# A change to a kernel

A Trainium2 kernel in raw Bass. Each change is traced through the code before it is run; then its result is given, and at the end why.

## The inputs

From the reference program:

~~~python
D_MODEL = 1024
BATCH = 1
SEQ = 512
DEPTH = 2
CHUNK = 64
N_EVEN = (DEPTH + 1) // 2
N_ODD = DEPTH // 2
LRU_WIDTH = 512
LRU_BLOCKS = 8
LRU_BLOCK = LRU_WIDTH // LRU_BLOCKS
LRU_CONV = 4
LRU_C = 8.0
SB_HEADS = 8
SB_HEAD_DIM = 64
SB_WIDTH = SB_HEADS * SB_HEAD_DIM
SB_QBLOCK = 128
EVEN_IN = 2 * LRU_WIDTH + 3 * SB_WIDTH
EVEN_MIX = LRU_WIDTH + SB_WIDTH
SW_HEADS = 16
SW_KV_HEADS = 4
SW_GROUPS = SW_HEADS // SW_KV_HEADS
SW_HEAD_DIM = 64
SW_WINDOW = 128
SW_WINDOW_CHUNKS = SW_WINDOW // CHUNK
ODD_IN = (SW_HEADS + 2 * SW_KV_HEADS) * SW_HEAD_DIM
ROPE_THETA = 10000.0
D_FF = 2816
FFN_CONV = 3
RMS_EPS = 1e-6
kernel_name = "hybrid_rglru_stickbreak_swa_convffn"
~~~

The reference program's inputs, by name, type and shape:

~~~text
x: float32 [1, 512, 1024]
positions: int32 [1, 512]
even_w_in: float32 [1, 1024, 2560]
even_conv_w: float32 [1, 4, 512]
even_conv_b: float32 [1, 512]
lru_w_a: float32 [1, 8, 64, 64]
lru_b_a: float32 [1, 8, 64]
lru_w_x: float32 [1, 8, 64, 64]
lru_b_x: float32 [1, 8, 64]
lru_lambda: float32 [1, 512]
even_w_out: float32 [1, 1024, 1024]
odd_w_qkv: float32 [1, 1024, 1536]
odd_sinks: float32 [1, 16]
odd_w_o: float32 [1, 1024, 1024]
ffn_w_up: float32 [2, 1024, 5632]
ffn_conv_w: float32 [2, 3, 5632]
ffn_conv_b: float32 [2, 5632]
ffn_w_down: float32 [2, 2816, 1024]
norm_mix_pre: float32 [2, 1024]
norm_mix_post: float32 [2, 1024]
norm_ffn_pre: float32 [2, 1024]
norm_ffn_post: float32 [2, 1024]
~~~

## The kernel

This version passes the check below. Parts that the changes do not touch are left out, as marked.

~~~python
from contextlib import ExitStack
import numpy as np
import concourse.bass as bass
from concourse import mybir
F32 = mybir.dt.float32
F32R = mybir.dt.float32r
BF16 = mybir.dt.bfloat16
I32 = mybir.dt.int32
ALU = mybir.AluOpType
ACT = mybir.ActivationFunctionType
AX = mybir.AxisListType
P = 128
T = 512
D = 1024
DT = D // P
TT = T // P
# ... lines 17 to 29 left out
UK = 8
# ... lines 31 to 33 left out
N_IN, N_OUT, N_UP, N_DOWN, N_QKV = 10, 4, FT, 4 * len(DOWN_K), 6
U_IN = 0
U_OUT = [N_IN, 0]
U_UP = [U_OUT[0] + N_OUT, 0]
U_DOWN = [U_UP[0] + N_UP, 0]
U_QKV = U_DOWN[0] + N_DOWN
U_OUT[1] = U_QKV + N_QKV
U_UP[1] = U_OUT[1] + N_OUT
U_DOWN[1] = U_UP[1] + N_UP
N_UNITS = U_DOWN[1] + N_DOWN
# ... lines 44 to 50 left out
def group_of(u):
    shift = 0
    for layer in range(2):
        if u >= U_DOWN[layer] + N_DOWN:
            shift += G_SHIFT
        elif u >= U_DOWN[layer]:
            return U_DOWN[layer] - shift + (u - U_DOWN[layer]) // len(DOWN_K)
# ... lines 58 to 66 left out
SHIFTED = {2, 7, U_UP[0] + 1, U_QKV, U_QKV + 1, U_QKV + 2, U_UP[1] + 1, *(U_DOWN[0] + 9 + c for c in range(3))}
# ... lines 68 to 76 left out
def pre_sums(p):
    return (DT - 1) * p
# ... lines 79 to 93 left out
    return 16 * sum(slot(v) == slot(u) for v in range(2, u + 1))
def build(nc, io, out):
    es = ExitStack()
    def sem(name):
        return es.enter_context(nc.semaphore(name))
    base = (nc.sbuf_base + 31) // 32 * 32
    where = [base]
    def at(name, shape, dt, offset):
        return nc.alloc_sbuf_tensor_at(name, shape, dt, offset=offset)
    def size(shape, dt):
        n = 2 if dt == BF16 else 4
        for s in shape[1:]:
            n *= s
        return (n + 31) // 32 * 32
    def begin_at(r):
        where[0] += (r - where[0]) % 512
    def place(name, shape, dt):
        t = at(name, shape, dt, where[0])
        where[0] += size(shape, dt)
        return t
    w_raw, w_lo, w_hi = [], [], []
    for s in range(RING):
        w_lo.append(at(f"w_lo{s}", [P, UK, 2, P], F32R, where[0]))
# ... lines 117 to 122 stand in the diff
    hx_hi = place("hx_hi", [P, DT, T], F32R)
    hx_lo_f32 = at("hx_lo_f32", [P, DT, T], F32, where[0])
    hx_lo = place("hx_lo", [P, DT, T], F32R)
    const = place("const", [P, 2 * P + 2], F32)
    ident, ones = (const[:, P * i:P * i + P] for i in range(2))
    inv_freq, rope_sign = const[:, 2 * P:2 * P + 1], const[:, 2 * P + 1:2 * P + 2]
    nearest = place("nearest", [P, T], F32)
    vec = place("vec", [P, V_ROWS0 + 2 * V_ROWSF], F32)
    nlam = place("nlam", [P, LT], F32)
    plam = place("plam", [P, LT], F32)
    narrow = place("narrow", [P, 10, 8], F32)
    std = place("std", [P, TT], F32)
    rcol = place("rcol", [P, TT], F32)
    sink = place("sink", [P, 8], F32)
    nsink = place("nsink", [P, 8], F32)
    sink_row = place("sink_row", [P, 16], F32)
    rbc = place("rbc", [P, T], F32)
    tables_at = where[0]
    cos_t = place("cos_t", [P, T], F32)
    sin_t = place("sin_t", [P, T], F32)
    sumsq_at = where[0]
    sumsq = place("sumsq", [P, T], F32)
    tmp0 = where[0]
# ... lines 146 to 150 left out
    g0 = where[0]
    big0 = g0 + 320
    g_hi = place("g_hi", [P, FT, T], F32R)
    g_lo = place("g_lo", [P, FT, T], F32R)
    where[0] += big0 - g0
    assert where[0] <= nc.sbuf_usable_end, (where[0], nc.sbuf_usable_end)
    sq = [at(f"sq{b}", [P, T], F32, tmp0 + (0, 2, 3)[b] * T * 4) for b in range(3)]
    diag = at("diag", [P, TT, P], F32, tmp0 + T * 4)
    class big:
        at_ = big0
    def inbig(name, shape, dt):
        t = at(name, shape, dt, big.at_)
        big.at_ += size(shape, dt)
        assert big.at_ <= where[0], name
        return t
    SPAN = sum(T - P * j for j in range(TT))
    ROWS_AT = {3: 0, 2: T, 0: 2 * T - P, 1: 2 * T}
    KEYS_AT = {j: ROWS_AT[TT - 1 - j] for j in range(TT)}
    yb_hi = inbig("yb_hi", [P, LT, T], F32R)
    yb_lo = inbig("yb_lo", [P, LT, T], F32R)
    v0 = inbig("v0", [P, TT, LRU], F32)
    q_at = big.at_
    qT = inbig("qT", [P, LT, T], F32)
    K_AT = [big.at_, sumsq_at, tmp0 + 2 * T * 4, tmp0 + 3 * T * 4]
    kT = [inbig("kT0", [P, T], F32), sumsq] + [at(f"kT{2 + i}", [P, T], F32, tmp0 + (2 + i) * T * 4) for i in range(2)]
    sig = [inbig(f"sig{e}", [P, 2 * SPAN], F32) for e in range(2)]
    keep, taken = ([t[:, SPAN * i:SPAN * i + SPAN] for t in sig] for i in range(2))
    w_keys = keep
    warm = at("warm", [P, HALF], F32, big0)
    lru0 = big.at_
    xc = inbig("xc", [P, LT, T], F32)
    ya_hi = at("ya_hi", [P, LT, T], F32R, big.at_)
    lru_a = at("lru_a", [P, LT, T], F32, big.at_)
    lru_r = inbig("lru_r", [P, LT, T], F32)
    ya_lo = at("ya_lo", [P, LT, T], F32R, big.at_)
    lru_i = inbig("lru_i", [P, LT, T], F32)
    gr = at("gr", [P, LT, T], F32, big.at_)
    xc_sw = at("xc_sw", [P, LT, T], F32, big.at_)
    lru_th = inbig("lru_th", [P, LT, T], F32)
    pos_i = at("pos_i", [P, T], I32, big.at_)
    assert big.at_ + T * 4 <= nc.sbuf_usable_end
# ... lines 192 to 201 stand in the diff
        shifted.append((at(f"w_lo_s{s}", [P, UK, 2, P], F32R, a), at(f"w_raw_s{s}", [P, UK, 2, P], F32, a),
                        at(f"w_hi_s{s}", [P, UK, 2, P], F32R, a + UK * 2 * P * 4)))
    for slots, t in ((w_lo, hx_lo), (w_raw, hx_lo_f32)):
        for u in (U_LAST_OUT, U_OUT_END):
            assert OWN_SLOT.index(u) == len(slots) - RING
            slots.append(t[:, :, HALF:T].rearrange("p k (b n) -> p k b n", b=2))
    big.at_ = big0
    y_hi = inbig("y_hi", [P, DT, T], F32R)
    y_lo = inbig("y_lo", [P, DT, T], F32R)
    mix0 = big.at_
    big.at_ = mix0
    qr = inbig("qr", [P, KV, NCH, 2, CHUNK], F32)
    kk = at("kk", [P, KV, T], F32, tmp0)
    assert tmp0 + KV * T * 4 <= big0
    v1 = inbig("v1", [P, TT, KV * HD], F32)
    v1s = inbig("v1s", [P, TT, KV * HD], F32)
    rp, rsw = [], []
    for i in range(2):
        if i:
            w_hi.append(at("w_hi_o", [P, UK, 2, P], F32R, big.at_))
        rp.append([inbig(f"rp{i}{b}", [P, T], F32) for b in range(2)])
        rsw.append([inbig(f"rsw{i}{b}", [P, T], F32) for b in range(2)])
    w_hi.append(at("w_hi_e", [P, UK, 2, P], F32R, q_at))
    for lo, raw, hi in shifted:
        w_lo.append(lo)
        w_raw.append(raw)
        w_hi.append(hi)
# ... lines 229 to 235 stand in the diff
        return ps[:, T * b:T * (b + n)]
    OUT0_BANKS = [6, 0, 4, 2]
    def wide(w):
        return w[:].rearrange("p (k a) b n -> p k (a b n)", a=2)
    def wide_bank(half, t):
        g = group_of(U_DOWN[1])
        if half == 0:
            return bank((group_banks(g), group_banks(g) + 1, 6, 7)[t])
        return bank((group_banks(g + 2), group_banks(g + 2) + 1, turn_bank(0), turn_bank(1))[t])
    def turn_bank(i):
        return group_banks(group_of(U_DOWN[1]) + 1) + i % 2
    def tokens_of(h):
        return slice(HALF * h, HALF * h + HALF)
    def halves(t):
        return t.rearrange("p (h c) -> p h c", h=2)
    def out_tile(u, b0, b):
        if u in HALVED:
            return bank(b0, 2).rearrange("p (h b c) -> p b h c", h=2, b=2)[:, b]
        return halves(bank(b0 + b))
    def group_banks(g):
        if g == G_QKV + N_QKV - 1:
            return 0
# ... lines 258 to 264 left out
    S_BANKS, T_BANK, O_BANK = 4, 6, 7
# ... lines 266 to 272 left out
    warm_ready = sem("warm_ready")
    const_in, nearest_in, vec_in, pos_in, gates_in, sink_in = (sem(n) for n in (
        "const_in", "nearest_in", "vec_in", "pos_in", "gates_in", "sink_in"))
    x_loaded = [sem(f"x_loaded{i}") for i in range(DT)]
    first_in = [sem(f"first_in{n}") for n in range(10)]
    first_hi, first_lo, pregain_in = sem("first_hi"), sem("first_lo"), sem("pregain_in")
    w_loaded = [sem(f"w_loaded{s}") for s in range(RING + len(OWN_SLOT))]
    up_first = sem("up_first")
    w_hi_done, w_lo_done, unit_done, group_evac = (sem(n) for n in (
        "w_hi_done", "w_lo_done", "unit_done", "group_evac"))
    half_mm, half_evac = sem("half_mm"), sem("half_evac")
    hx_hi_done, hx_ready, post_t, x_new, m_first = (sem(n) for n in (
        "hx_hi_done", "hx_ready", "post_t", "x_new", "m_first"))
    sq_done, sum_done, ms_mm, std_done, rcol_done, diag_done, bc_mm, rbc_done = (sem(n) for n in (
        "sq_done", "sum_done", "ms_mm", "std_done", "rcol_done", "diag_done", "bc_mm", "rbc_done"))
    psq_done, psum_done, pms_mm, pstd_done, prcol_done, pdiag_done, pbc_mm = (sem(n) for n in (
        "psq_done", "psum_done", "pms_mm", "pstd_done", "prcol_done", "pdiag_done", "pbc_mm"))
    ahalf_mm, ahalf_evac = sem("ahalf_mm"), sem("ahalf_evac")
    psq_last = sem("psq_last")
    setup_v, setup_a = sem("setup_v"), sem("setup_a")
    xc_swapped = sem("xc_swapped")
    xc_center, xc_tap, gate_mm, gate_act, lru_act, lru_dve = (sem(n) for n in (
        "xc_center", "xc_tap", "gate_mm", "gate_act", "lru_act", "lru_dve"))
    y_hi_done, y_ready = sem("y_hi_done"), sem("y_ready")
    ya_hi_done, ya_ready, yb_hi_done, yb_ready = (sem(n) for n in ("ya_hi_done", "ya_ready", "yb_hi_done", "yb_ready"))
    z_mm, sig_done, left_done, w_done, w_turned, w_copied, av_mm, lru_sq = (sem(n) for n in (
        "z_mm", "sig_done", "left_done", "w_done", "w_turned", "w_copied", "av_mm", "lru_sq"))
    scaled, center, tapped, gelu_done, prod_done, g_hi_done, g_ready = (sem(n) for n in (
        "scaled", "center", "tapped", "gelu_done", "prod_done", "g_hi_done", "g_ready"))
    rope_sw = [[sem(f"rope_swapped{i}{b}") for b in range(2)] for i in range(2)]
    rope_raw, rope_tables, rope_cos, rope_mul, rope_done, v_shift, v_raw = (sem(n) for n in (
        "rope_raw", "rope_tables", "rope_cos", "rope_mul", "rope_done", "v_shift", "v_raw"))
# ... lines 305 to 312 stand in the diff
    def ffn_vec(layer, what, j):
        return FFN_TAPS + V_ROWSF * layer + 2 * FT * what + j
    def gain(which, layer, i):
        c = 16 * which + 8 * layer + i
        return vec[:, c:c + 1]
    def col(c):
        return vec[:, bass.ds(c, 1)] if not isinstance(c, int) else vec[:, c:c + 1]
    def tile_(t, i):
        return t[:, bass.ds(i, 1), :].rearrange("p a t -> p (a t)") if not isinstance(i, int) else t[:, i, :]
    def sw_kw(s, c):
        return HD if s % 2 == 0 and c == 0 else P
    def by_head(t):
        return t.rearrange("p (h c) -> p h c", h=2)
    def y_tokens(t, s):
        kv, hf = s // 2, s % 2
        return t[:, 2 * kv:2 * kv + 2, HALF * hf:HALF * hf + HALF].rearrange("p g (c t) -> p g c t", t=CHUNK)
    def values_out():
        return bank(O_BANK).rearrange("p (c g t) -> p g c t", c=4, g=2)
    def split_at(layer, u):
        return {0: u + 4, 1: None, 2: None}.get(u - U_UP[layer], u + 2)
    block = es.enter_context(nc.Block())
    FIRST_K = [(0, 1), (1, 2), (2, 4), (4, 6), (6, 8)]
    LAST_PIECE = 2 * len(FIRST_K) - 2
# ... lines 336 to 344 left out
    def load_piece(engine, n):
        u, ks = first_piece(n)
        engine.dma_start(w_raw[u][:, ks].rearrange("p k b n -> p k (b n)"), io["even_w_in"][4 + 2 * u][:, ks]).then_inc(first_in[n], 16)
    @block.sync
    def _(sp_):
        def slot_free(u, i=None, per=0):
            if i is not None:
                sp_.wait_ge(unit_done, i * per + (u - RING + 1))
            elif slot_before(u) >= 0:
                sp_.wait_ge(unit_done, slot_before(u) + 1)
        def load(u, src, dst=None):
            sp_.dma_start(w_raw[buffer(u)][:] if dst is None else dst, src).then_inc(w_loaded[slot(u)], 16)
        def cols(w, c0):
            return w[c0 // (2 * P)]
        def whole(s, k=UK):
            return w_raw[s][:, 0:k].rearrange("p k b n -> p k (b n)")
# ... lines 361 to 365 left out
        def load_x(i):
            sp_.dma_start(x[:, i, :], io["x_t"][P * i:P * i + P, :]).then_inc(x_loaded[i], 16)
        load_x(0)
        load_piece(sp_, 0)
        load_piece(sp_, 1)
        load_x(1)
        load_piece(sp_, 2)
        load_piece(sp_, 3)
        for q in (2, 4, 6):
            load_x(q)
            load_piece(sp_, 2 + q)
            load_piece(sp_, 3 + q)
            load_x(q + 1)
        sp_.dma_start(const[:], io["consts"][:, 0:2 * P + 2]).then_inc(const_in, 16)
        sp_.dma_start(nearest[:], io["consts"][:, 2 * P + 2:]).then_inc(nearest_in, 16)
        sp_.dma_start(vec[:, 16:], io["vectors"][:, 16:]).then_inc(vec_in, 16)
        load_cols(2, w_in, order[2])
        sp_.dma_start(pos_i[:], io["positions"][0:1, :].broadcast_to([P, T])).then_inc(pos_in, 16)
        sp_.dma_start(sink_row[:], io["odd_sinks"][0:1, :].broadcast_to([P, 16])).then_inc(sink_in, 16)
        for g, name in enumerate(("lru_w_a", "lru_w_x")):
            wv = io[name][0].rearrange("(i a) c d -> a c i d", a=2)
            for a in range(2):
                r = HD * (a if g == 0 else 1 - a)
                sp_.dma_start(gate_w[r:r + HD, g, :, HD * a:HD * a + HD], wv[a]).then_inc(gates_in, 16)
        for u in range(3, N_IN):
            load_cols(u, w_in, order[u])
            if u == 7:
                sp_.wait_ge(xc_tap, 3 * LT)
                for a in range(2):
                    r = HD * (1 - a)
                    sp_.dma_start(xc_sw[r:r + HD], xc[HD * a:HD * a + HD]).then_inc(xc_swapped, 16)
        for layer in range(2):
            if layer == 1:
                def swap_halves(i):
                    for b in range(2):
                        sp_.wait_ge(rope_raw, 2 * i + b + 1)
                        for a in range(4):
                            c = a ^ 1
                            sp_.dma_start(rsw[i % 2][b][32 * a:32 * a + 32, :], rp[i % 2][b][32 * c:32 * c + 32, :]).then_inc(rope_sw[i % 2][b], 16)
                for j, c0 in enumerate((D, 0, D + KV * HD, 256)):
# ... lines 406 to 410 left out
                sp_.wait_ge(rope_done, 4)
                for kv in range(KV):
                    a, b = kv % 2, 1 - kv % 2
                    sp_.dma_start(kk[HD * b:HD * b + HD, kv, :], kk[HD * a:HD * a + HD, kv, :]).then_inc(k_copied, 16)
                sp_.wait_ge(v_raw, 4)
                sp_.dma_start(v1s[0:64, 1:TT, :], v1[64:128, 0:TT - 1, :]).then_inc(v_shift, 16)
                sp_.dma_start(v1s[64:128, 1:TT, :], v1[0:64, 1:TT, :]).then_inc(v_shift, 16)
                for i in (2, 3, 4):
                    swap_halves(i)
                    load_cols(U_OUT[1] + i - 2, io["odd_w_o"], 256 * (i - 2))
                sp_.wait_ge(unit_done, U_QKV + N_QKV)
                load_cols(U_LAST_OUT, io["odd_w_o"], 768)
                sp_.wait_ge(rope_done, 12)
                sp_.dma_start(last_gain[:], io["norm_ffn_post"][1:2, :].broadcast_to([P, D])).then_inc(last_gain_in, 16)
            if layer == 0:
                for j in range(N_OUT):
                    if U_OUT[0] + j == U_OUT_END:
                        sp_.wait_ge(unit_done, N_IN)
                    load_cols(U_OUT[0] + j, io["even_w_out"], 256 * j)
            w_up = io["ffn_w_up"][layer]
            def load_up(u, j, i=None):
                slot_free(u, i, RING)
                load(u, w_up[bass.ds(j, 1)].rearrange("a p k b n -> p (a k) b n"))
            if layer == 0:
                sp_.wait_ge(av_mm, PAIRS)
            else:
                sp_.wait_ge(o_mm, SW_STEPS)
            for j in range(4):
                load_up(U_UP[layer] + j, j)
            with sp_.Fori(0, 6) as i:
# ... lines 441 to 452 stand in the diff
                k0, k1 = DOWN_K[c]
                slot_free(u, i if per else None, per)
                column = bass.ds(i, 1) if per else slice(i, i + 1)
                load(u, w_down[column, :, k0:k1].rearrange("a p k n -> p (a k) n"), whole(buffer(u), k1 - k0))
            with sp_.Fori(0, 3) as i:
                for c in range(len(DOWN_K)):
                    load_down(U_DOWN[0] + c, c, i, RING)
            for c in range(len(DOWN_K)):
                load_down(U_DOWN[0] + 9 + c, c, 3)
        for t in range(TT):
            for h in range(2):
                half = slice(h * D // 2, (h + 1) * D // 2)
                sp_.wait_ge(out_done, 2 * t + h + 1)
                sp_.dma_start(out[0, P * t:P * t + P, half], m_tok[:, t, half]).then_inc(stored, 16)
        sp_.wait_ge(stored, 16 * 2 * TT)
    @block.gpsimd
    def _(pool):
        def pre_norm(p):
            for i in range(1, DT):
                pool.wait_ge(sq_done, DT * p + i + 1)
                if i == 1:
                    pool.wait_ge(pms_mm, 2 * p)
# ... lines 475 to 521 left out
    def _(act):
        def split_hi(u, k=UK, i=None, per=RING, cnt=0):
# ... lines 524 to 526 left out
            act.activation(w_hi[buffer(u)][:, 0:k], w_raw[buffer(u)][:, 0:k], ACT.Copy).then_inc(w_hi_done, 1)
        def square(p, i, src):
# ... lines 529 to 532 left out
            act.activation(sq[i % 2][:], src, ACT.Square).then_inc(sq_done, 1)
        def root(p):
            act.wait_ge(ms_mm, p + 1)
            act.activation(std[:], bank(7)[:, 0:TT], ACT.Sqrt, scale=1.0 / D, bias=eps).then_inc(std_done, 1)
        def post_square(bi, q, src):
# ... lines 538 to 545 left out
            if q in (last_square(bi, 0), last_square(bi, 1)):
                act.activation(sq[q % 3][:, 0:HALF], src[:, 0:HALF], ACT.Square).then_inc(psq_done, 1)
                act.activation(sq[q % 3][:, HALF:T], src[:, HALF:T], ACT.Square).then_inc(psq_last, 1)
                return
            act.activation(sq[q % 3][:], src, ACT.Square).then_inc(psq_done, 1)
        def post_root(bi, h):
            act.wait_ge(pms_mm, 2 * bi + h + 1)
            act.activation(std[:, 2 * h:2 * h + 2], bank(7)[:, 2 * h:2 * h + 2], ACT.Sqrt, scale=1.0 / D, bias=eps).then_inc(pstd_done, 1)
        eps = narrow[:, 9, 0:1]
        def first_split_hi(n):
            u, ks = first_piece(n)
            act.wait_ge(first_in[n], 16)
            act.activation(w_hi[u][:, ks], w_raw[u][:, ks], ACT.Copy).then_inc(piece_signal(n, first_hi, w_hi_done), 1)
# ... lines 559 to 570 left out
        for i in range(2, DT):
# ... lines 572 to 577 left out
        for i in (DT - 2, DT - 1):
# ... lines 579 to 596 left out
        def sb_copy(h):
            act.wait_ge(w_turned, h + 1)
            act.activation(w_keys[h % 2], z_of(h), ACT.Copy).then_inc(w_copied, 1)
        def sb_out(p):
            act.wait_ge(av_mm, p + 1)
            act.activation(yb_hi[:, p, :], bank(SB_OUT), ACT.Copy).then_inc(yb_hi_done, 1)
# ... lines 603 to 606 left out
        def lru_gates():
            for t in range(LT):
                for b, (dst, bias) in enumerate(((lru_r, V_BA), (lru_i, V_BX))):
                    act.wait_ge(gate_mm, 2 * t + b + 1)
                    act.activation(dst[:, t, :], gate_bank(2 * t + b), ACT.Sigmoid, bias=col(bias + t)).then_inc(gate_act, 1)
# ... lines 612 to 666 left out
        for t in (0, 2):
            act.wait_ge(lru_dve, 3 + LT + 1 + t // 2)
            act.activation(ya_hi[:, t:t + 2], xc[:, t:t + 2], ACT.Copy).then_inc(ya_hi_done, 1)
# ... lines 670 to 686 left out
        def half_out(bi, h, j, u):
            i = 3 if bi == 1 else 1 + j
            half_square(bi, h, j, u)
            act.activation(m[:, 2 * i:2 * i + 2, tokens_of(h)], halves(out_half_bank(u, h)),
                           ACT.Copy).then_inc(group_evac if h else ahalf_evac, 1)
        def raw(i):
# ... lines 693 to 696 left out
            for b in range(2):
                act.activation(halves(rp[i % 2][b][:]), out_tile(u, group_banks(group_of(u)), b), ACT.Copy,
                               scale=SCALE if i else 1.0).then_inc(rope_raw, 1)
        def boundary(bi, which, layer, last, splits):
            def hi(h, i):
                act.wait_ge(x_new, 2 * DT * bi + DT * h + i + 1)
# ... lines 703 to 713 left out
            for i in range(DT):
# ... lines 715 to 722 left out
            for i in range(DT):
# ... lines 724 to 734 left out
        def ffn_up(layer, j, u, i=None):
# ... lines 736 to 745 left out
            v = split_at(layer, u)
            if v is not None:
                split_hi(v, i=i, cnt=16)
            act.wait_ge(tapped, 4 * f + 3)
            act.activation(cg[:], cg[:], ACT.Gelu_apprx_tanh).then_inc(gelu_done, 1)
            act.wait_ge(prod_done, f + 1)
            act.activation(tile_(g_hi, j), cv[:], ACT.Copy).then_inc(g_hi_done, 1)
        def token_squares(half, t):
            if half == 0 and t == TT - 1:
                act.wait_ge(unit_done, U_DOWN[1] + len(WIDE_K))
            else:
                act.wait_ge(mtok_mm, (TT - 1) * half + t + 1)
            if TT * half + t >= 2:
                act.wait_ge(mtok_sq, TT * half + t - 1)
            act.activation(sq[t % 2][:], wide_bank(half, t), ACT.Square, accum_out=narrow[:, t, half:half + 1]).then_inc(mtok_sq, 1)
        def last_down():
            n = len(WIDE_K)
            for half in range(2):
                for c in range(n):
                    v = U_DOWN[1] + n * half + c + 2
                    if v < N_UNITS:
                        k0, k1 = WIDE_K[(c + 2) % n]
# ... lines 768 to 778 stand in the diff
                        act.wait_ge(tok_sum, t + 1)
                        act.activation(std[:, t:t + 1], narrow[:, t, 4:5], ACT.Sqrt, scale=1.0 / D, bias=eps).then_inc(tok_std, 1)
        def ffn(layer):
            for j in range(3):
                ffn_up(layer, j, U_UP[layer] + j)
            with act.Fori(0, 5) as i:
                for j in range(RING):
                    ffn_up(layer, i * RING + (3 + j), U_UP[layer] + 3 + j, i)
            for j in range(18, FT):
                ffn_up(layer, j, U_UP[layer] + j)
            if layer == 1:
                last_down()
                return
            for mp in range(4):
                for c in range(3):
                    u = U_DOWN[0] + 3 * mp + c
                    v = u + 2
                    if v < U_DOWN[0] + N_DOWN:
                        k0, k1 = DOWN_K[(3 * mp + c + 2) % 3]
                        split_hi(v, k1 - k0)
                    if c == 2 and mp < 3:
                        whole_squares(1, mp, u)
        out_projection(0)
# ... lines 802 to 808 left out
        for t in range(TT):
# ... lines 810 to 826 left out
        def sw_copy(s, q):
# ... lines 828 to 830 left out
            act.activation(probT[s % 2][:, 4 * q:4 * q + 4, :], bank(T_BANK).rearrange("p (e k) -> p e k", k=P),
                           ACT.Copy).then_inc(pt_copied, 1)
        def sw_out(s):
            act.wait_ge(o_mm, s + 1)
            act.activation(y_tokens(y_hi, s), values_out(), ACT.Copy).then_inc(y_hi_done, 1)
# ... lines 836 to 855 left out
    def _(dve):
        def split_lo(u, k=UK, i=None):
            s = buffer(u)
            dve.wait_ge(w_hi_done, u + 1 if i is None else i * RING + (u + 1))
            dve.tensor_tensor(w_lo[s][:, 0:k], w_raw[s][:, 0:k], w_hi[s][:, 0:k], ALU.subtract).then_inc(w_lo_done, 1)
        def split_lo_part(u, k0, k1):
            s = buffer(u)
            dve.wait_ge(w_hi_done, u + 1)
            ins = dve.tensor_tensor(w_lo[s][:, k0:k1], w_raw[s][:, k0:k1], w_hi[s][:, k0:k1], ALU.subtract)
            if k1 == UK:
                ins.then_inc(w_lo_done, 1)
        def split_columns(u):
            s = buffer(u)
            dve.wait_ge(w_hi_done, u + 1)
            for b, done in enumerate((up_first, w_lo_done)):
                dve.tensor_tensor(w_lo[s][:, :, b], w_raw[s][:, :, b], w_hi[s][:, :, b], ALU.subtract).then_inc(done, 1)
        def inverse_rms(p):
# ... lines 873 to 877 left out
            for t in range(TT):
                ins = dve.tensor_scalar(diag[:, t, :], ident, rcol[:, t:t + 1], None, ALU.mult)
            ins.then_inc(diag_done, 1)
        def post_inverse(bi, h):
# ... lines 882 to 884 left out
            for t in (2 * h, 2 * h + 1):
                ins = dve.tensor_scalar(diag[:, t, :], ident, rcol[:, t:t + 1], None, ALU.mult)
# ... lines 887 to 892 left out
        def first_split_lo(n):
            u, ks = first_piece(n)
            piece_wait(dve, n, first_hi, w_hi_done)
            dve.tensor_tensor(w_lo[u][:, ks], w_raw[u][:, ks], w_hi[u][:, ks], ALU.subtract).then_inc(piece_signal(n, first_lo, w_lo_done), 1)
# ... lines 897 to 909 left out
        dve.tensor_copy(w_hi[0][:, 0:1], w_raw[0][:, 0:1]).then_inc(first_hi, 1)
# ... lines 911 to 917 left out
        for i in range(2, DT):
# ... lines 919 to 925 left out
        for i in (DT - 2, DT - 1):
# ... lines 927 to 934 left out
        chain = sem("setup_chain")
# ... lines 936 to 1118 left out
        def boundary(bi, post, pre, last, splits):
            def normed(h, i):
# ... lines 1121 to 1126 left out
                if i:
                    dve.wait_ge(x_new, 2 * DT * bi + DT * h + i)
                dve.scalar_tensor_tensor(out=bank(6 + h)[:, HALF:T], in0=m[:, i, tokens_of(h)], scalar=gain(*post, i),
                                         in1=bank(6 + h)[:, 0:HALF], op0=ALU.mult, op1=ALU.mult).then_inc(post_t, 1)
            def add(h, i):
                dve.wait_ge(post_t, 2 * DT * bi + DT * h + i + 1)
                dve.tensor_tensor(x[:, i, tokens_of(h)], x[:, i, tokens_of(h)], bank(6 + h)[:, HALF:T], ALU.add).then_inc(x_new, 1)
            def lo(h, i):
                dve.wait_ge(hx_hi_done, DT + 2 * DT * bi + DT * h + i + 1)
# ... lines 1136 to 1138 left out
            for h in range(2):
# ... lines 1140 to 1143 left out
                for i in range(DT):
# ... lines 1145 to 1147 left out
                    if i + 2 < DT:
# ... lines 1149 to 1162 left out
        def ffn_up(layer, j, u, i=None):
# ... lines 1164 to 1167 left out
            if i is not None or j or layer:
                dve.wait_ge(tapped, 4 * f)
            dve.tensor_tensor(halves(ug[:]), out_tile(u, b0, 0), halves(rbc[:]), ALU.mult).then_inc(scaled, 1)
            dve.tensor_tensor(halves(uv[:]), out_tile(u, b0, 1), halves(rbc[:]), ALU.mult).then_inc(group_evac, 1)
            for s in (1, 2):
                for b, (src, dst) in enumerate(((ug, cg), (uv, cv))):
                    if s == 1:
                        dve.wait_ge(center, 2 * f + b + 1)
                    else:
                        dve.wait_ge(tapped, 4 * f + b + 1)
                    dve.scalar_tensor_tensor(out=dst[:, s:], in0=src[:, 0:T - s], scalar=col(ffn_vec(layer, 2 - s, j + FT * b)),
                                             in1=dst[:, s:], op0=ALU.mult, op1=ALU.add).then_inc(tapped, 1)
            v = split_at(layer, u)
            if i is None and j == 3:
                split_columns(v)
            elif v is not None:
                split_lo(v, i=i)
            dve.wait_ge(gelu_done, f + 1)
            dve.wait_ge(tapped, 4 * f + 4)
            dve.tensor_tensor(cv[:], cg[:], cv[:], ALU.mult).then_inc(prod_done, 1)
            dve.wait_ge(g_hi_done, f + 1)
            dve.tensor_tensor(tile_(g_lo, j), cv[:], tile_(g_hi, j), ALU.subtract).then_inc(g_ready, 1)
# ... lines 1190 to 1195 stand in the diff
            cols = slice(T * half, T * half + T)
            dve.tensor_tensor(m_tok[:, t, cols], wide_bank(half, t), last_gain[:, cols], ALU.mult).then_inc(mtok_done, 1)
            if half == 0:
                return
            dve.wait_ge(tok_std, t + 1)
# ... lines 1201 to 1207 stand in the diff
                                         in1=x_tok[:, t, part], op0=ALU.mult, op1=ALU.add).then_inc(out_done, 1)
        def last_down():
            n = len(WIDE_K)
            for half in range(2):
                for c in range(n):
                    v = U_DOWN[1] + n * half + c + 2
# ... lines 1214 to 1219 stand in the diff
            for j in range(6):
                ffn_up(layer, j, U_UP[layer] + j)
            with dve.Fori(0, 4) as i:
                for j in range(RING):
                    ffn_up(layer, i * RING + (6 + j), U_UP[layer] + 6 + j, i)
            for j in range(18, FT):
                ffn_up(layer, j, U_UP[layer] + j)
            if layer == 1:
                last_down()
                return
            for mp in range(4):
                for c in range(3):
                    u = U_DOWN[0] + 3 * mp + c
                    v = u + 2
                    if v < U_DOWN[0] + N_DOWN:
                        k0, k1 = DOWN_K[(3 * mp + c + 2) % 3]
                        split_lo(v, k1 - k0)
                    if c == 2 and mp < 3:
                        m_copy(1, mp, u)
        out_projection(0)
        boundary(0, (1, 0), (2, 0), [U_OUT[0] + j for j in (1, 2, 3)], [U_UP[0] + j for j in (1, 2, 3)])
        ffn(0)
        boundary(1, (3, 0), (0, 1), [U_QKV - 1], [U_QKV + j for j in range(3)])
        def rope_finish(i):
            u = ROPE_UNITS[i]
            r, sw = rp[i % 2], rsw[i % 2]
            for b in range(2):
                src = out_tile(u, group_banks(group_of(u)), b)
                dve.wait_ge(rope_sw[i % 2][b], 64 * (i // 2 + 1))
                if i == 0:
                    ins = dve.tensor_tensor(halves(r[b][:]), src, halves(cos_t[:]), ALU.mult)
                else:
                    ins = dve.scalar_tensor_tensor(out=halves(r[b][:]), in0=src, scalar=SCALE, in1=halves(cos_t[:]),
# ... lines 1253 to 1328 left out
    def _(pe):
        def three(dst, s_hi, s_lo, r_hi, r_lo, first, last):
            pe.matmul(dst, s_hi, r_hi, start=first, stop=False)
            pe.matmul(dst, s_hi, r_lo, start=False, stop=False)
            return pe.matmul(dst, s_lo, r_hi, start=False, stop=last)
        def unit_ready(u, i=None):
            pe.wait_ge(w_lo_done, u + 1 if i is None else i * RING + (u + 1))
        def banks_free(g, i=None):
            if i is not None:
                pe.wait_ge(group_evac, i * RING + evacuated(g - 3))
            elif g >= 3:
                q = g - G_QKV
                if 3 <= q <= 7:
                    pe.wait_ge(rope_cos, {3: 2, 4: 4, 5: 6, 6: 8, 7: 10}[q])
                elif q == 8:
                    pe.wait_ge(ex_done, SW_STEPS)
                else:
                    pe.wait_ge(group_evac, evacuated(g - 3))
        def weights(u, k, b):
            s = buffer(u)
            return w_hi[s][:, k, b, :], w_lo[s][:, k, b, :]
        def columns(u, ks, src, b0, k_first=0, k_last=UK - 1, koff=0, signal_first=False, hooks=None):
            for b in range(2):
                for k in ks:
                    if hooks and (b, k) in hooks:
                        hooks[b, k]()
                    last = three(bank(b0 + b), *weights(u, k, b), src[0][:, k + koff, :], src[1][:, k + koff, :],
# ... lines 1356 to 1359 left out
        def tokens(u, b0, hooks):
            s = buffer(u)
            for t in range(TT):
                dst = ps[:, T * b0 + 256 * t:T * b0 + 256 * t + 256]
                tt = slice(P * t, P * t + P)
                for k in range(UK):
                    if (t, k) in hooks:
                        hooks[t, k]()
                    r = [w[s][:, k].rearrange("p b n -> p (b n)") for w in (w_hi, w_lo)]
                    last = three(dst, hx_hi[:, k, tt], hx_lo[:, k, tt], r[0], r[1], k == 0, k == UK - 1)
# ... lines 1370 to 1373 left out
        def mean_square(p):
# ... lines 1375 to 1377 left out
            for t in range(TT):
                last = pe.matmul(bank(7)[:, t:t + 1], sumsq[:, P * t:P * t + P], ones[:, 0:1], start=t == 0, stop=t == TT - 1)
            last.then_inc(ms_mm, 1)
        def post_mean_square(bi, h):
# ... lines 1382 to 1389 left out
            for t in (2 * h, 2 * h + 1):
                c = P * (t - 2 * h)
                srcs = (sumsq[:, P * t:P * t + P], sq[q % 3][:, HALF + c:HALF + c + P])[0:h + 1]
                for i, src in enumerate(srcs):
                    last = pe.matmul(bank(7)[:, t:t + 1], src, ones[:, 0:1], start=i == 0 and t == 2 * h, stop=i == h and t == 2 * h + 1)
# ... lines 1395 to 1429 left out
        def unit(u, src, i=None, hooks=None):
            g = group_of(u)
            banks_free(g, i)
            unit_ready(u, i)
            columns(u, range(UK), src, group_banks(g), signal_first=src is y, hooks=hooks).then_inc(unit_done, 1)
# ... lines 1435 to 1446 left out
        def half(n, between=None):
            u, b = n // 2, n % 2
            dst = bank(half_bank(n))
# ... lines 1450 to 1454 left out
            if u in (2, 7):
                for t in (2 * b, 2 * b + 1):
                    tt = slice(P * t, P * t + P)
                    for k in range(UK):
                        if between:
                            between(UK * (t % 2) + k)
                        r = [w[buffer(u)][:, k].rearrange("p b n -> p (b n)") for w in (w_hi, w_lo)]
                        last = three(dst[:, 256 * (t % 2):256 * (t % 2) + 256], hx_hi[:, k, tt], hx_lo[:, k, tt], r[0], r[1], k == 0, k == UK - 1)
            else:
                for k in range(UK):
                    last = three(dst, *weights(u, k, b), hx_hi[:, k, :], hx_lo[:, k, :], k == 0, k == UK - 1)
# ... lines 1466 to 1484 left out
        def sb_turn(h):
            pe.wait_ge(w_done, h + 1)
            c0 = T * sb_set(h)
            for j in range(TT):
                for q in range(j, TT):
                    c = c0 + KEYS_AT[j] + P * (q - j)
                    last = pe.transpose(ps[:, c:c + P], taken[h % 2][:, ROWS_AT[q] + P * j:ROWS_AT[q] + P * j + P], ident)
            last.then_inc(w_turned, 1)
        def turn_at(h, at):
            return lambda k: sb_turn(h) if k == at else None
        def sb_av(p):
# ... lines 1496 to 1498 left out
            for j in range(TT):
                for e in range(2):
                    c = HD * (2 * p + e)
                    last = pe.matmul(bank(SB_OUT)[HD * e:HD * e + HD, P * j:T], v0[:, j, c:c + HD],
                                     w_keys[e][:, KEYS_AT[j]:KEYS_AT[j] + T - P * j], start=j == 0, stop=j == TT - 1, skip_group_check=True)
            last.then_inc(av_mm, 1)
        def lru_gate(t):
# ... lines 1506 to 1511 left out
            for g, src in enumerate((xc, xc_sw)):
                for a in range(2):
                    rows = slice(HD * (a if g == 0 else 1 - a), HD * (a if g == 0 else 1 - a) + HD)
                    cols = slice(HD * a, HD * a + HD)
                    last = pe.matmul(gate_bank(2 * t + g)[cols, :], gate_w[rows, g, t, cols], src[rows, t, :], start=True, stop=True)
# ... lines 1517 to 1525 left out
        def out_whole(layer, ks, first=False, end=False):
# ... lines 1527 to 1535 left out
        def out_half(layer, j, h, k, first, last):
            u = U_OUT[layer] + j
            hi, lo = mixer_out(layer, k)
            for b in range(2):
                dst = out_half_bank(u, h)[:, tokens_of(b)]
                ins = three(dst, *weights(u, k, b), hi[:, tokens_of(h)], lo[:, tokens_of(h)], first and b == 0, last and b == 1)
            return ins
        def down_half(u, h, k, k0):
            for b in range(2):
                dst = bank(group_banks(group_of(u)) + h)[:, tokens_of(b)]
                ins = three(dst, *weights(u, k - k0, b), g_hi[:, k, tokens_of(h)], g_lo[:, k, tokens_of(h)],
                            k == 0 and b == 0, k == FT - 1 and b == 1)
            return ins
        def first_half(u, h, k):
            for b in range(2):
                dst = bank(group_banks(group_of(u)) + h)[:, tokens_of(b)]
                ins = three(dst, *weights(u, k, b), hx_hi[:, k, tokens_of(h)], hx_lo[:, k, tokens_of(h)], k == 0 and b == 0,
# ... lines 1553 to 1588 left out
        def out_halves(layer):
            bi = 2 * layer
            for h in range(2):
                step = 0
                for j in (1, 2, 3):
# ... lines 1594 to 1598 left out
                    if layer == 1 and h == 1 and j == 3:
                        banks_free(group_of(u))
# ... lines 1601 to 1610 left out
        def down_halves():
            for h in range(2):
                for c, (k0, k1) in enumerate(DOWN_K):
                    u = U_DOWN[0] + 9 + c
                    if h == 0:
                        unit_ready(u)
                        if c == 0:
                            banks_free(group_of(u))
# ... lines 1619 to 1628 left out
        def first_units(bi, u):
            a_copied, evac = a_halves(bi) + (1 if bi == 1 else 3), evacuated(group_of(u) - 1)
            pe.wait_ge(ahalf_evac, a_copied)
            for j in range(2):
                unit_ready(u + j)
                for k in range(UK):
# ... lines 1635 to 1638 left out
                    pe.wait_ge(hx_ready, DT + 2 * DT * bi + k + 1)
                    first_half(u + j, 0, k)
            pe.wait_ge(group_evac, evac)
            for k in range(UK):
                pe.wait_ge(hx_ready, 2 * DT + 2 * DT * bi + k + 1)
# ... lines 1644 to 1647 left out
            if bi == 1:
                banks_free(group_of(u + 2))
# ... lines 1650 to 1654 left out
        def ffn(layer, bi):
# ... lines 1656 to 1659 left out
            banks_free(group_of(u0 + 5))
# ... lines 1661 to 1663 left out
            for j in range(6, 8):
                unit(u0 + j, hx)
            with pe.Fori(2, 6) as i:
                for j in range(RING):
                    unit(u0 + 2 + j, hx, i=i)
            for j in range(20, FT):
                unit(u0 + j, hx)
            if layer == 1:
                return
            g_up = group_of(U_DOWN[0])
            for mp in range(3):
                b0 = group_banks(g_up + mp)
                banks_free(g_up + mp)
                for c, (k0, k1) in enumerate(DOWN_K):
                    u = U_DOWN[0] + 3 * mp + c
                    unit_ready(u)
                    pe.wait_ge(g_ready, k1)
                    columns(u, range(k1 - k0), gg, b0, k_last=FT - 1, koff=k0, signal_first=c == 2).then_inc(unit_done, 1)
        def wide_part(half, t, c):
            u = U_DOWN[1] + len(WIDE_K) * half + c
            k0, k1 = WIDE_K[c]
            r_hi, r_lo = wide(w_hi[buffer(u)]), wide(w_lo[buffer(u)])
            for k in range(k0, k1):
# ... lines 1687 to 1699 stand in the diff
            banks_free(g_end)
            for c in range(n):
                unit_ready(U_DOWN[1] + c)
                pe.wait_ge(g_ready, FT + WIDE_K[c][1])
                for t in range(TT):
                    last = wide_part(0, t, c)
# ... lines 1706 to 1717 stand in the diff
                    last = wide_part(1, t, c)
                last.then_inc(unit_done, 1)
            for c in range(WIDE_TAIL, n):
                unit_ready(U_DOWN[1] + n + c)
            for t in range(TT):
                for c in range(WIDE_TAIL, n):
                    last = wide_part(1, t, c)
                last.then_inc(mtok_mm, 1)
        def sw_scores(s):
            kv, hf = s // 2, s % 2
            if s == 0:
                pe.wait_ge(k_copied, 64)
                pe.wait_ge(v_raw, TT)
            else:
                pe.wait_ge(ex_done, s)
            pe.wait_ge(rope_done, 4 + 2 * (kv + 1))
            for c in range(4):
                kw = sw_kw(s, c)
                k0 = max(CHUNK * (4 * hf + c - 1), 0)
                for h in range(2):
                    rows = slice(HD * h, HD * h + HD)
                    dst = bank(S_BANKS + h)[:, P * c:P * c + kw]
                    last = pe.matmul(dst, qr[rows, kv, 4 * hf + c].rearrange("p g t -> p (g t)"), kk[rows, kv, k0:k0 + kw],
                                     start=True, stop=True)
            last.then_inc(s_mm, 1)
        def sw_turn(s, q):
# ... lines 1744 to 1746 left out
            for c in range(4):
                kw = sw_kw(s, c)
                last = pe.transpose(bank(T_BANK)[0:kw, P * c:P * c + P], prob[s % 2][:, 4 * q + c, 0:kw], ident)
# ... lines 1750 to 1775 left out
        def out_begin(j):
            banks_free(group_of(U_OUT[1] + j))
# ... lines 1778 to 1848 left out
    for layer in range(2):
        rows += [inputs["ffn_conv_w"][layer].reshape(-1, P), inputs["ffn_conv_b"][layer].reshape(-1, P)]
    return np.concatenate(rows).T
def _consts():
# ... lines 1853 to 1857 left out
    half = HD // 2
    c[:, 2 * P] = (10000.0 ** (-np.arange(half) / half)).astype(np.float32)[np.arange(P) % half]
    c[:, 2 * P + 1] = np.where(np.arange(P) % HD < half, -1.0, 1.0)
# ... lines 1861 to 1870 left out
def kernel(**inputs):
# ... lines 1872 to 1880 left out
    out = nc.dram_tensor("out", (1, T, D), F32, kind="ExternalOutput").ap()
# ... lines 1882 to 1884 left out
~~~

## The check

Each version is built for the chip and then run in the instruction-level simulator with its race detector on. The run must end, and the outputs must be finite and agree with the reference within bounds. A version can fail by a data race, a semaphore race, a deadlock, NaN or inf, wrong values, a read of memory that it has not written, or a refusal by the build. The simulator fills memory that was never written with NaN and refuses most reads of bytes that still belong to an earlier tile. The race detector takes semaphore waits and drains, with what follows from them, as order. Queue order serves between TensorE's matmuls and transposes, except in the row-tile case below; on another engine it does not order a compute instruction's write after an earlier compute instruction's read, whatever the distance. It also counts as data races, when nothing orders them, two engines on one PSUM bank and 32-partition quadrant, reads included; two matmuls from different row tiles of one tiling mode into one bank and quadrant; and two Pool instructions in which different Q7 cores both read or both write the same 16 partitions, the cores being counted from each operand's start partition. A wait on an engine's compute instruction covers its earlier compute instructions. Most reads of SBUF or PSUM bytes last written under another tensor's name are refused, padding included.

## Change 1, to the kernel above

~~~diff
--- before.py
+++ after.py
@@ -117,6 +117,7 @@
         w_raw.append(place(f"w_raw{s}", [P, UK, 2, P], F32))
         w_hi.append(place(f"w_hi{s}", [P, UK, 2, P], F32R))
         where[0] += SLOT_PAD
+    x_at = where[0]
     x = place("x", [P, DT, T], F32)
     m_at = where[0]
     m = at("m", [P, DT, T], F32, m_at)
@@ -192,10 +193,10 @@
     gate_w = at("gate_w", [P, 2, LT, P], F32, tables_at)
     ang, turns, angc = (at(n, [P, T], F32, big0 + (24 + i) * T * 4) for i, n in enumerate(("ang", "turns", "angc")))
     for layer in range(2):
-        x_at = big0 + (1 + layer) * DT * T * 4
-        w_lo.append(at(f"w_lo_x{layer}", [P, UK, 2, P], F32R, x_at))
-        w_raw.append(at(f"w_raw_x{layer}", [P, UK, 2, P], F32, x_at))
-        w_hi.append(at(f"w_hi_x{layer}", [P, UK, 2, P], F32R, x_at + DT * T * 4))
+        own_at = big0 + (1 + layer) * DT * T * 4
+        w_lo.append(at(f"w_lo_x{layer}", [P, UK, 2, P], F32R, own_at))
+        w_raw.append(at(f"w_raw_x{layer}", [P, UK, 2, P], F32, own_at))
+        w_hi.append(at(f"w_hi_x{layer}", [P, UK, 2, P], F32R, own_at + DT * T * 4))
     shifted = []
     for s in range(RING):
         a = base + s * (2 * UK * 2 * P * 4 + SLOT_PAD) + SHIFT
@@ -229,7 +230,8 @@
     prob = [inbig(f"prob{b}", [P, 8, P], F32) for b in range(2)]
     probT = [inbig(f"probT{b}", [P, 8, P], F32) for b in range(2)]
     m_tok = at("m_tok", [P, TT, D], F32, m_at)
-    x_tok = at("x_tok", [P, TT, D], F32, m_at + TT * D * 4)
+    x_tok = at("x_tok", [P, TT, D], F32, x_at)
+    x_turn = at("x_turn", [P, TT * D], F32, m_at + TT * D * 4)
     last_gain = at("last_gain", [P, D], F32, tables_at)
     ps = es.enter_context(nc.psum_tensor("ps", [P, 8 * T], F32))
     def bank(b, n=1):
@@ -305,8 +307,8 @@
     k_copied, sinkm_done = sem("k_copied"), sem("sinkm_done")
     s_mm, smax_done, negm_done, p_done, ex_done, sw_step, pn_done, pt_mm, pt_copied, o_mm = (sem(n) for n in (
         "s_mm", "smax_done", "negm_done", "p_done", "ex_done", "sw_step", "pn_done", "pt_mm", "pt_copied", "o_mm"))
-    last_gain_in, xtok_mm, xtok_copied, mtok_mm, mtok_sq, mtok_done = (sem(n) for n in (
-        "last_gain_in", "xtok_mm", "xtok_copied", "mtok_mm", "mtok_sq", "mtok_done"))
+    last_gain_in, x_turned, x_tok_in, mtok_mm, mtok_sq, mtok_done = (sem(n) for n in (
+        "last_gain_in", "x_turned", "x_tok_in", "mtok_mm", "mtok_sq", "mtok_done"))
     tok_sum, tok_std, tok_rms, out_done, stored = (sem(n) for n in ("tok_sum", "tok_std", "tok_rms", "out_done", "stored"))
     PHASES = [U_IN, U_OUT[0], U_UP[0], U_DOWN[0], U_QKV, U_OUT[1], U_UP[1], U_DOWN[1]]
     FFN_TAPS = V_ROWS0
@@ -441,12 +443,22 @@
                 for j in range(RING):
                     load_up(U_UP[layer] + 4 + j, i * RING + (4 + j), i)
             if layer == 1:
+                def move_x(a, b):
+                    if a == b == 0:
+                        sp_.wait_ge(x_turned, DT)
+                    src = x_turn[32 * a:32 * a + 32].rearrange("p (r b j) -> p b r j", b=4, j=32)[:, b]
+                    dst = x_tok[32 * b:32 * b + 32].rearrange("p t (k a j) -> p a (t k) j", a=4, j=32)[:, a]
+                    sp_.dma_start(dst, src).then_inc(x_tok_in, 16)
                 w_down = io["ffn_w_down_1"]
                 for half in range(2):
                     for c, (k0, k1) in enumerate(WIDE_K):
                         u = U_DOWN[1] + len(WIDE_K) * half + c
                         slot_free(u)
                         load(u, w_down[half, :, k0:k1], wide(w_raw[buffer(u)])[:, 0:k1 - k0])
+                        n = u - U_DOWN[1] - 3
+                        if 0 <= n < 8:
+                            move_x(n // 2, 2 * (n % 2))
+                            move_x(n // 2, 2 * (n % 2) + 1)
                 continue
             w_down = io["ffn_w_down_0"]
             def load_down(u, c, i, per=0):
@@ -768,11 +780,6 @@
                         split_hi(v, 2 * (k1 - k0))
                     if half == 1 and c == n - 1:
                         act.preload_act_table_set("sqrt_and_others")
-                    if half == 0 and c < 4:
-                        for i in (2 * c, 2 * c + 1):
-                            act.wait_ge(xtok_mm, i + 1)
-                            act.activation(x_tok[:, :, P * i:P * i + P], bank(turn_bank(i)).rearrange("p (t c) -> p t c", c=P),
-                                           ACT.Copy).then_inc(xtok_copied, 1)
                 for t in range(TT):
                     token_squares(half, t)
                     if half == 1:
@@ -1190,6 +1197,7 @@
         def token_gains(half, t):
             if half == t == 0:
                 dve.wait_ge(last_gain_in, 16)
+                dve.wait_ge(x_tok_in, 256)
             dve.wait_ge(mtok_sq, TT * half + t + 1)
             if half == 1:
                 dve.tensor_tensor(narrow[:, t, 4:5], narrow[:, t, 0:1], narrow[:, t, 1:2], ALU.add).then_inc(tok_sum, 1)
@@ -1201,7 +1209,6 @@
             dve.reciprocal(rcol[:, t:t + 1], std[:, t:t + 1]).then_inc(tok_rms, 1)
             dve.wait_ge(tok_rms, t + 1)
             dve.wait_ge(mtok_done, TT + t + 1)
-            dve.wait_ge(xtok_copied, DT)
             for h in range(2):
                 part = slice(h * D // 2, (h + 1) * D // 2)
                 dve.scalar_tensor_tensor(out=m_tok[:, t, part], in0=m_tok[:, t, part], scalar=rcol[:, t:t + 1],
@@ -1214,6 +1221,10 @@
                     if v < N_UNITS:
                         k0, k1 = WIDE_K[(c + 2) % n]
                         split_lo(v, 2 * (k1 - k0))
+                    if half == 0 and c < 2:
+                        for k in range(4 * c, 4 * c + 4):
+                            dve.transpose(x_turn[:].rearrange("p (t k c) -> p k t c", t=TT, k=DT)[:, k],
+                                          x[:, k, :].rearrange("p (t c) -> p t c", t=TT)).then_inc(x_turned, 1)
                 for t in range(TT):
                     token_gains(half, t)
         def ffn(layer):
@@ -1687,13 +1698,6 @@
                 last = three(wide_bank(half, t), g_hi[:, k, P * t:P * t + P], g_lo[:, k, P * t:P * t + P],
                              r_hi[:, k - k0], r_lo[:, k - k0], k == 0, k == FT - 1)
             return last
-        def turn_x(c):
-            for i in (2 * c, 2 * c + 1):
-                if i >= 2:
-                    pe.wait_ge(xtok_copied, i - 1)
-                for t in range(TT):
-                    last = pe.transpose(bank(turn_bank(i))[:, P * t:P * t + P], x[:, i, P * t:P * t + P], ident)
-                last.then_inc(xtok_mm, 1)
         def last_down():
             g_end = group_of(U_DOWN[1])
             n = len(WIDE_K)
@@ -1706,12 +1710,8 @@
                     if c == n - 1 and t < TT - 1:
                         last.then_inc(mtok_mm, 1)
                 last.then_inc(unit_done, 1)
-                if c < 4:
-                    if c == 0:
-                        banks_free(g_end + 1)
-                    turn_x(c)
+            banks_free(g_end + 1)
             banks_free(g_end + 2)
-            pe.wait_ge(xtok_copied, DT)
             for c in range(WIDE_TAIL):
                 unit_ready(U_DOWN[1] + n + c)
                 for t in range(TT):
~~~

### Trace

1. Hunks in order.
- Layout: `x_at` names the address of `x`; the loop's local address becomes `own_at`.
- `x_tok` moves from `m_at + TT*D*4` to `x_at`; a new `x_turn`, [P, 4096] F32, takes its old place.
- Semaphores `xtok_mm`, `xtok_copied` become `x_turned`, `x_tok_in`.
- SP: 16 `move_x` DMAs among the last 12 weight loads.
- ACT: eight PSUM copies removed.
- DVE: wait `x_tok_in >= 256`; `xtok_copied` wait removed; eight `dve.transpose`.
- PE: `turn_x` and its waits removed; `banks_free(g_end + 1)` moved behind half 0.

2. Addresses. `m = at(..., m_at)` does not advance `where[0]`, so `hx_hi` begins at `m_at` and takes 8*512*4 = 16384 bytes. `hx_lo` begins at `m_at + 16384`. `x_turn` is 4096*4 = 16384 bytes, exactly `hx_lo`. `x_tok` is 4*1024*4 = 16384 bytes, exactly `x`. No space is added. The own slots keep the same address expressions under `own_at`.

3. Is the index map right? The Trainium skill's VectorE page says its transpose turns each 32x32 block independently, SBUF to SBUF. Input `x[:, k, :]` as (t c) and output `x_turn` as (t k c)[:, k] are both [128, 4, 128], in runs that are multiples of 32. Partition 32a+i, column 1024t+128k+32b+j of `x_turn` thus holds feature 128k+32a+j of token 128t+32b+i.
`move_x(a, b)` reads partitions 32a.. and columns 128r+32b+j with r = 8t+k. It writes `x_tok` partitions 32b.., column 128k+32a+j of tile t, with (t k) in the same order. Row i goes to partition 32b+i, feature 128k+32a+j: the token-major place. For a=1, b=2, k=3, t=1, i=5, j=7: feature 423, token 197; destination partition 69, tile 1, column 423, and 128+69 = 197. The map holds.
The merge (t k) has strides 1024 and 128 with eight k, so it is one step of 128.

4. Are the operands legal? Each DMA is [32 partitions, 32, 32] F32 on both sides, partitions in dim 0 only, last dim contiguous in 128-byte runs: 1024 descriptors over 16 engines, far under 65,535. It is a plain copy with no cast on SP. The transposes have one SBUF input and one SBUF output, fp32, on all 128 partitions. The skill names no fp32 exclusion for the DVE transpose, though its timing is for bf16; some doubt about the builder remains.

5. Coverage. Eight transposes of 512 columns write all 4096 columns of `x_turn` under that name before any DMA reads it. In SP, `RING` follows from `6*RING + 4 = FT` = 22 units, so it is 3. The split indices run to `N_UNITS`, 12 down units, so `len(WIDE_K)` is 6. `n` runs from -3 to 8; 0..7 pass the test, at offsets 3..10. The pairs are (0;0,1), (0;2,3), ... (3;2,3): all 16 blocks once, 16*16 = 256. The wait is 256, the full total, so sharing one semaphore among in-flight DMAs is harmless: no intermediate value is waited on.

6. Does the write of `x_turn` overtake PE reads of `hx_lo`? The first transpose follows `split_lo(U_DOWN[1]+2)` on DVE, which waits `w_hi_done` for that unit. ACT's split needs its load, and SP issued the load after `slot_free`: `unit_done` of the previous user of that slot, three units back, which is U_DOWN[1]-1, the last up unit. That matmul comes behind every `hx` matmul on PE. The removed xtok_mm path is therefore not needed for this order. The chain `unit_done`, load, `w_hi_done`, `dve.wait_ge` closes it.

7. Do the DMAs into `x_tok` overtake readers of `x`? `move_x(0,0)` waits `x_turned >= DT`, and all eight transposes are the last readers of `x`. The earlier ACT reads lie before `w_hi_done` increments that DVE waited for; DVE's own earlier work is covered by the same wait. The transposes' read of the boundary's last `x_new` result is ordered through ACT's `x_new` wait and DVE's `hx_hi_done` wait. Closed, including against same-engine staleness.

8. Can it deadlock? SP at offset 3 loads first and then waits for `x_turned` 8. The second four transposes come after `split_lo` of offset 3, whose load is already issued. Its `slot_free` needs unit offset 0, which PE does without any transpose. So the first `move_x` proceeds.
The stricter case is DVE's `wait_ge(x_tok_in, 256)` in `token_gains(0, 0)`. The last moves stand behind the load of offset 10, whose slot needs unit offset 7 done, that is half 1, c=1. Does offset 7 need DVE work behind that wait?

9. DVE splits v = 2..7 in half 0 for c = 0..5, all before `token_gains(0, 0)`. ACT likewise splits 2..7 before its `token_squares`. So `w_lo_done` reaches offset 7. Offset 8's split, behind the wait, is needed only by unit 8, and offset 10 does not wait for that. `WIDE_TAIL` is at least 3, since offset 11's slot needs unit 8's `unit_done` in the passing code; so units 6 and 7 signal. The half 1 banks are those of groups g+2 and g+1, while half 0 uses group g plus 6 and 7; PE does not wait for half 0's evacuation. `banks_free(g_end + 1)` and `(g_end + 2)` need up-group evacuations, already done by DVE in `ffn_up`. Offset 7 completes, offset 10 loads, the moves finish and DVE passes. The margin is one unit: a move at offset 11 would have needed unit 8 and hung. Closed.

10. Removed waits on PE and ACT. `xtok_copied` protected the turn banks from half 1; nothing writes or reads them between the up evacuation and half 1 now, and `banks_free(g_end + 1)` still precedes half 1. ACT's `token_squares` writes `sq` only after `unit_done` or `mtok_mm`, which stand behind PE's `g_ready` waits, so earlier DVE temporaries are covered.

11. The final read. `scalar_tensor_tensor` reads `x_tok[:, t, part]` only in half 1, behind the `x_tok_in` wait on the same engine, and every byte is written under `x_tok`. No later writer touches `x_turn` or `x_tok`. `m_tok` lies over `hx_hi`, disjoint from both.

12. Weighing. No fault follows from the printed lines. The riskiest access is the DMA into `x_tok` over `x`, closed by `sp_.wait_ge(x_turned, DT)`; the riskiest wait is `x_tok_in` 256, closed by the splits through offset 7 preceding `token_gains`. Remaining doubt: the builder's treatment of the 3-D fp32 transpose. Forecast: passes.

Verdict before the run: it passes the check (chance of passing: 84 in 100).

### Result

The version passed the check. It also gave the right result on a Trainium2 chip.

## Why change 1 passed

A near version failed with a data race:

~~~text
RaceCondition: Single-core race (core 0)
WRITE(x_turn_149) without proper synchronization with prior op READ(hx_hi_60) which is PE instruction #4207, but this WRITE is only synchronized with PE instructions through #4132.
Prior Instruction I-7888 :  PE Matmult out=[dt.float32@ps_set+2560:[[4096, 128], [1, 512]]] in=[dt.float32r@hx_hi_60_set:[[4096, 128], [1, 512]], dt.float32r@w_lo1_52_set+128:[[2048, 128], [1, 128]]] start_tensor_calc=False stop_tensor_calc=False tile_size=(128, 128) tile_position=(0, 0) 
[cut]
~~~

From that version to this one (the hunks that bear on the fault; 2 others are left out):

~~~diff
--- before.py
+++ after.py
@@ -232,5 +232,5 @@
     m_tok = at("m_tok", [P, TT, D], F32, m_at)
     x_tok = at("x_tok", [P, TT, D], F32, x_at)
-    x_turn = at("x_turn", [P, TT * D], F32, m_at)
+    x_turn = at("x_turn", [P, TT * D], F32, m_at + TT * D * 4)
     last_gain = at("last_gain", [P, D], F32, tables_at)
     ps = es.enter_context(nc.psum_tensor("ps", [P, 8 * T], F32))
@@ -1218,4 +1222,8 @@
                         k0, k1 = WIDE_K[(c + 2) % n]
                         split_lo(v, 2 * (k1 - k0))
+                    if half == 0 and c < 2:
+                        for k in range(4 * c, 4 * c + 4):
+                            dve.transpose(x_turn[:].rearrange("p (t k c) -> p k t c", t=TT, k=DT)[:, k],
+                                          x[:, k, :].rearrange("p (t c) -> p t c", t=TT)).then_inc(x_turned, 1)
                 for t in range(TT):
                     token_gains(half, t)
@@ -1223,8 +1231,4 @@
             for j in range(6):
                 ffn_up(layer, j, U_UP[layer] + j)
-                if layer == 1 and 2 <= j:
-                    dve.wait_ge(x_new, 3 * 2 * DT)
-                    for k in (2 * j - 4, 2 * j - 3):
-                        dve.transpose(x_turn[:].rearrange("p (t k c) -> p k t c", t=TT, k=DT)[:, k], x[:, k, :].rearrange("p (t c) -> p t c", t=TT)).then_inc(x_turned, 1)
             with dve.Fori(0, 4) as i:
                 for j in range(RING):
~~~

The easiest break is the first `dve.transpose`: `x_turn` takes the bytes of `hx_lo`, which every layer 1 up unit reads (one of the three matmuls in `three`). The change keeps this right by where the transposes stand, behind `split_lo` of unit `U_DOWN[1] + 2`. That split waits on `w_hi_done`. ACT raises it after the unit's load, which SP issues after `slot_free`. With `RING` 3 the slot's previous unit is likely `U_DOWN[1] - 1`, the last up unit (`slot_before` and the lines of `split_hi` ahead of its activation are left out), so `unit_done` covers all `hx` matmuls.

The near version put `x_turn` at `m_at`, over `hx_hi`, and issued the transposes in `ffn`, after the `ffn_up` calls for j = 2 to 5, adding only a wait on `x_new`. That wait covers DVE's results, and the waits in `ffn_up` cover at most the PE work of the units it had consumed. Later up units still read `hx_hi`.

The message says just this: the write of `x_turn` is ordered only through PE #4132, while #4207 reads `hx_hi_60`. The write is one of the transposes, the buffer's only writers.

The rule, given by the check and the message, is that a wait must order a write after an earlier read on another engine. Moving the address alone to `hx_lo` would leave up matmuls reading the overwritten operand (not run).

The trace in hindsight. The forecast was right. Step 6 decided it: the chain from `unit_done` through the load and `w_hi_done` to DVE is what the near version lacked. Its "three units back" follows from 4 + 6 * `RING` = 22, but rests on the left-out `slot_before`; step 7's ACT reads of `x` are likewise partly left out. Step 9 recounts correctly: DVE splits offsets 2 to 7 before its wait for 256, the last moves follow the load at offset 10, which needs offset 7. The result settles the doubt of steps 4 and 12: the fp32 transpose over three-dimensional patterns builds and gives the right values, on the chip too.

To carry over. When a new buffer is laid over a matmul operand, find the wait that puts its first write behind the last matmul reading that operand; a wait on copied data that is ready before those matmuls, such as `x_new`, does not give that order.
